# A change to a kernel

A Trainium2 kernel in Tile. Each change is traced through the code before it is run; then its result is given, and at the end why.

## The reference

~~~python
import math
import jax, jax.numpy as jnp
from jax import lax
import numpy as np
D_MODEL = 1024
BATCH = 1
SEQ = 1024
DEPTH = 2
N_META = 16
CHUNK = 64
N_PAD = (-N_META) % CHUNK
DN_HEADS = 4
DN_HEAD_DIM = 128
DN_WIDTH = DN_HEADS * DN_HEAD_DIM
SC_GROUPS = 4
SC_WIDTH = D_MODEL - DN_WIDTH
MIX_WIDTH = DN_WIDTH + SC_WIDTH
DN_CONV = 3
SC_CONV = 3
D_FF = ((-(-8 * D_MODEL // 3) + 255) // 256) * 256
RMS_EPS = 1e-6
L2_EPS = 1e-6
IN_SIZES = (3 * DN_WIDTH, DN_WIDTH, 2 * DN_HEADS, 2 * DN_HEADS, SC_WIDTH, SC_WIDTH, SC_WIDTH)
IN_WIDTH = 4 * DN_WIDTH + 4 * DN_HEADS + 3 * SC_WIDTH
kernel_name = "hymba_gdn_shortconv_encoder"
def rmsnorm(x, w):
    xf = x.astype(jnp.float32)
    y = xf * lax.rsqrt(jnp.mean(xf * xf, axis=-1, keepdims=True) + RMS_EPS)
    return (y * w.astype(jnp.float32)).astype(x.dtype)
def l2norm(x):
    xf = x.astype(jnp.float32)
    return xf * lax.rsqrt(jnp.sum(xf * xf, axis=-1, keepdims=True) + L2_EPS)
def depthwise_conv_centred(x, w):
    K, C = w.shape
    return lax.conv_general_dilated(
        x, w.astype(x.dtype)[:, None, :], window_strides=(1,),
        padding=[(K // 2, K // 2)], dimension_numbers=('NWC', 'WIO', 'NWC'),
        feature_group_count=C)
def chunk_gated_delta_rule(q, k, v, g, beta):
    Bsz, T, H, Dk = q.shape
    Dv = v.shape[-1]
    N = T // CHUNK
    def to_chunks(t):
        return jnp.swapaxes(t.reshape((Bsz, N, CHUNK) + t.shape[2:]), 2, 3)
    q = to_chunks(q) * (Dk ** -0.5)
    k = to_chunks(k)
    v = to_chunks(v)
    g = to_chunks(g)
    beta = to_chunks(beta)
    G = jnp.cumsum(g, axis=-1)
    incl = jnp.tril(jnp.ones((CHUNK, CHUNK), dtype=bool))
    strict = jnp.tril(jnp.ones((CHUNK, CHUNK), dtype=bool), -1)
    decay_mat = jnp.exp(jnp.where(incl, G[..., :, None] - G[..., None, :], -jnp.inf))
    kb = k * beta[..., None]
    vb = v * beta[..., None]
    M = jnp.where(strict, jnp.einsum('bnhid,bnhjd->bnhij', kb, k) * decay_mat, 0.0)
    A = M + jnp.eye(CHUNK, dtype=M.dtype)
    u = lax.linalg.triangular_solve(A, vb, left_side=True, lower=True, unit_diagonal=True)
    w = lax.linalg.triangular_solve(A, kb * jnp.exp(G)[..., None], left_side=True, lower=True,
                                    unit_diagonal=True)
    attn = jnp.einsum('bnhid,bnhjd->bnhij', q, k) * decay_mat
    q_dec = q * jnp.exp(G)[..., None]
    k_dec = k * jnp.exp(G[..., -1:] - G)[..., None]
    g_last = jnp.exp(G[..., -1])
    def step(S, inp):
        u_c, w_c, qd_c, kd_c, a_c, gl_c = inp
        v_new = u_c - jnp.einsum('bhcd,bhde->bhce', w_c, S)
        o = jnp.einsum('bhcd,bhde->bhce', qd_c, S) + jnp.einsum('bhij,bhje->bhie', a_c, v_new)
        S = S * gl_c[..., None, None] + jnp.einsum('bhcd,bhce->bhde', kd_c, v_new)
        return S, o
    S0 = jnp.zeros((Bsz, H, Dk, Dv), jnp.float32)
    xs = tuple(jnp.moveaxis(t, 1, 0) for t in (u, w, q_dec, k_dec, attn, g_last))
    _, o = lax.scan(step, S0, xs)
    o = jnp.transpose(o, (1, 0, 3, 2, 4))
    return o.reshape(Bsz, T, H, Dv)
def hybrid_mixer(h, w_in, conv_qkv_w, a_log, dt_bias, dn_norm_w, sc_conv_w, w_out):
    Bsz, L, _ = h.shape
    proj = h @ w_in.astype(h.dtype)
    idx = list(np.cumsum(IN_SIZES)[:-1])
    qkv, z, b_raw, a_raw, sc_b, sc_c, sc_h = jnp.split(proj, idx, axis=-1)
    qkv = jax.nn.silu(depthwise_conv_centred(qkv, conv_qkv_w))
    q, k, v = jnp.split(qkv, 3, axis=-1)
    q = l2norm(q.reshape(Bsz, L, DN_HEADS, DN_HEAD_DIM))
    k = l2norm(k.reshape(Bsz, L, DN_HEADS, DN_HEAD_DIM))
    v = v.reshape(Bsz, L, DN_HEADS, DN_HEAD_DIM).astype(jnp.float32)
    beta = jax.nn.sigmoid(b_raw.astype(jnp.float32)).reshape(Bsz, L, 2, DN_HEADS)
    g = -jnp.exp(a_log.astype(jnp.float32)) * jax.nn.softplus(
        a_raw.astype(jnp.float32).reshape(Bsz, L, 2, DN_HEADS) + dt_bias.astype(jnp.float32))
    def lpad(t):
        return jnp.pad(t, ((0, 0), (N_PAD, 0)) + ((0, 0),) * (t.ndim - 2))
    def flip(t):
        return jnp.flip(t, axis=1)
    qp, kp, vp, gp, bp = lpad(q), lpad(k), lpad(v), lpad(g), lpad(beta)
    o_fwd = chunk_gated_delta_rule(qp, kp, vp, gp[:, :, 0], bp[:, :, 0])
    o_bwd = flip(chunk_gated_delta_rule(flip(qp), flip(kp), flip(vp),
                                        flip(gp[:, :, 1]), flip(bp[:, :, 1])))
    o = (o_fwd + o_bwd)[:, N_PAD:]
    o = o * lax.rsqrt(jnp.mean(o * o, axis=-1, keepdims=True) + RMS_EPS)
    zf = z.astype(jnp.float32).reshape(Bsz, L, DN_HEADS, DN_HEAD_DIM)
    o = (o * dn_norm_w.astype(jnp.float32) * jax.nn.silu(zf)).reshape(Bsz, L, DN_WIDTH)
    o = o.astype(h.dtype)
    y_sc = sc_b * depthwise_conv_centred(sc_c * sc_h, sc_conv_w)
    mix = jnp.concatenate([o, y_sc], axis=-1)
    return mix @ w_out.astype(h.dtype)
def swiglu(h, w_gate_up, w_down):
    gate, up = jnp.split(h @ w_gate_up.astype(h.dtype), 2, axis=-1)
    return (jax.nn.silu(gate) * up) @ w_down.astype(h.dtype)
def setup_inputs(seed: int = 0) -> dict:
    key = jax.random.key(seed)
    ks = jax.random.split(key, 16)
    f32 = jnp.float32
    x = jax.random.normal(ks[0], (BATCH, SEQ, D_MODEL), f32)
    meta_tokens = jax.random.normal(ks[1], (N_META, D_MODEL), f32)
    norm1_w = 1.0 + 0.01 * jax.random.normal(ks[2], (DEPTH, D_MODEL), f32)
    w_in = jax.random.normal(ks[3], (DEPTH, D_MODEL, IN_WIDTH), f32) * D_MODEL ** -0.5
    conv_qkv_w = jax.random.normal(ks[4], (DEPTH, DN_CONV, 3 * DN_WIDTH), f32) * DN_CONV ** -0.5
    a_log = jnp.log(jax.random.uniform(ks[5], (DEPTH, 2, DN_HEADS), f32, minval=1.0, maxval=16.0))
    dt = jnp.exp(jax.random.uniform(ks[6], (DEPTH, 2, DN_HEADS), f32,
                                    minval=math.log(1e-3), maxval=math.log(1e-1)))
    dt_bias = dt + jnp.log(-jnp.expm1(-dt))
    dn_norm_w = 1.0 + 0.01 * jax.random.normal(ks[7], (DEPTH, DN_HEAD_DIM), f32)
    sc_conv_w = jax.random.normal(ks[8], (DEPTH, SC_CONV, SC_WIDTH), f32) * SC_CONV ** -0.5
    w_out = jax.random.normal(ks[9], (DEPTH, MIX_WIDTH, D_MODEL), f32) * MIX_WIDTH ** -0.5
    norm2_w = 1.0 + 0.01 * jax.random.normal(ks[10], (DEPTH, D_MODEL), f32)
    w_gate_up = jax.random.normal(ks[11], (DEPTH, D_MODEL, 2 * D_FF), f32) * D_MODEL ** -0.5
    w_down = jax.random.normal(ks[12], (DEPTH, D_FF, D_MODEL), f32) * D_FF ** -0.5
    final_norm_w = 1.0 + 0.01 * jax.random.normal(ks[13], (D_MODEL,), f32)
    return {"x": x, "meta_tokens": meta_tokens, "norm1_w": norm1_w, "w_in": w_in,
            "conv_qkv_w": conv_qkv_w, "a_log": a_log, "dt_bias": dt_bias,
            "dn_norm_w": dn_norm_w, "sc_conv_w": sc_conv_w, "w_out": w_out,
            "norm2_w": norm2_w, "w_gate_up": w_gate_up, "w_down": w_down,
            "final_norm_w": final_norm_w}
def reference(x, meta_tokens, norm1_w, w_in, conv_qkv_w, a_log, dt_bias, dn_norm_w,
              sc_conv_w, w_out, norm2_w, w_gate_up, w_down, final_norm_w):
    Bsz = x.shape[0]
    meta = jnp.broadcast_to(meta_tokens.astype(x.dtype)[None], (Bsz, N_META, D_MODEL))
    h = jnp.concatenate([meta, x], axis=1)
    for l in range(DEPTH):
        h = h + hybrid_mixer(rmsnorm(h, norm1_w[l]), w_in[l], conv_qkv_w[l], a_log[l],
                             dt_bias[l], dn_norm_w[l], sc_conv_w[l], w_out[l])
        h = h + swiglu(rmsnorm(h, norm2_w[l]), w_gate_up[l], w_down[l])
    h = rmsnorm(h, final_norm_w)
    return h[:, N_META:]
_drawn_inputs = setup_inputs
def setup_inputs(seed=0):
    import zlib
    import numpy as np
    out = dict(_drawn_inputs(seed))
    spreads = {}
    factors = {'meta_tokens': 2.865,
     'norm1_w': 3.116,
     'dn_norm_w': 8.0,
     'norm2_w': 6.153,
     'final_norm_w': 5.486}
    for name, (base, spread) in spreads.items():
        noise = np.random.default_rng([zlib.crc32(name.encode()), seed]).standard_normal(out[name].shape)
        drawn = base * np.exp(spread * noise) if base else spread * noise
        out[name] = __import__('jax').numpy.asarray(drawn.astype(out[name].dtype))
    for name, factor in factors.items():
        out[name] = (out[name] * factor).astype(out[name].dtype)
    return out
~~~

## The kernel

This version passes the check below. Parts that the changes do not touch are left out, as marked.

~~~python
from contextlib import ExitStack
import concourse.bass as bass
import concourse.tile as tile
from concourse import mybir
from concourse._compat import with_exitstack
F32 = mybir.dt.float32
F32R = mybir.dt.float32r
BF16 = mybir.dt.bfloat16
AF = mybir.ActivationFunctionType
ALU = mybir.AluOpType
DEPTH = 2
D = 1024
KT = 8
NMETA = 16
L = 1040
# ... lines 16 to 23 left out
P_L = 65
P_N1, P_N2, P_CV, P_SC, P_DN = 0, 8, 16, 52, 64
P_W = 2 * P_L + 8
FULL = [(0, 348), (348, 694), (694, 1040)]
# ... lines 28 to 32 left out
def trunk(ctx: ExitStack, tc: tile.TileContext, xT, w_in, w_ba, w_out, w_gu, w_dn,
          par_d, alog_d, dtb_d, cst_d, eye_d, out):
    nc = tc.nc
    sb = ctx.enter_context(tc.tile_pool(name="sb", bufs=1))
    wp = ctx.enter_context(tc.tile_pool(name="wp", bufs=3))
    dram = ctx.enter_context(tc.tile_pool(name="dram", bufs=1, space=bass.MemoryType.DRAM))
# ... lines 39 to 43 left out
    def big(tag, dt=F32):
        return sb.tile([128, 4, L], dt, tag=tag, name=nm(tag))
# ... lines 46 to 51 left out
    def bank(tag):
        return psp.tile([128, 512], F32, tag=tag, bufs={"acc": 3, "a": 1, "f": 2, "b": 2}[tag], name=nm("p" + tag))
    def pa():
        return bank("a")
    turn = [0]
    def pacc():
        return bank("acc")
    def pwide():
        turn[0] += 1
        return bank(("acc", "f", "acc", "f", "acc")[turn[0] % 5])
    def pfirst():
        turn[0] += 1
        return bank(("f", "f", "acc")[turn[0] % 3])
    dep = mybir.DependencyInfo(mybir.DependencyClass.Sync, mybir.DependencyReason.DATA)
    def after(ins, prev):
        if prev is not None:
            tc.add_manual_dep(ins.ins, prev.ins.name, dep, reason="order")
        return ins
    def at_prio(p):
        tc.cur_priority = p
    mm = nc.tensor.matmul
    act = nc.scalar.activation
    tt = nc.vector.tensor_tensor
# ... lines 75 to 77 left out
    dma = nc.sync.dma_start
    adma = nc.scalar.dma_start
    qdma = nc.gpsimd.dma_start
    par = sb.tile([128, P_W], F32, name="par")
    dma(par, par_d)
# ... lines 83 to 85 left out
    act(out=epsc, in_=ones[:, 0:1], func=AF.Copy, scale=EPS)
    spin = bank("a")
    [mm(spin[:, 0:128], ones, ones, start=True, stop=True) for _ in range(13)]
# ... lines 89 to 92 left out
    def wsplit(src, hi, lo, raw=None):
# ... lines 94 to 97 left out
        lastw[0] = act(out=hi, in_=raw[:, 0:kk, :], func=AF.Copy)
        lastw[1] = tt(out=lo, in0=raw[:, 0:kk, :], in1=hi.bitcast(F32), op=ALU.subtract)
    def wload(src, nk):
        res = []
        step = min(nk, WK)
        for k0 in range(0, nk, step):
# ... lines 104 to 107 left out
            for k in range(kk):
                res.append((hi[:, k, :], lo[:, k, :]))
        return res
    def dense_by_halves(ws, xs, chunks, evac, tags):
        banks = [bank(t) for t in tags]
        K = len(xs)
        for a in range(0, K, K // 2):
            for ps, (n0, n1) in zip(banks, chunks):
                for k in range(a, a + K // 2):
                    (wh, wl), (xh, xl) = ws[k], xs[k]
                    mm(ps[:, :n1 - n0], wh, xh[:, n0:n1], start=(k == 0), stop=False)
                    mm(ps[:, :n1 - n0], wh, xl[:, n0:n1], start=False, stop=False)
                    mm(ps[:, :n1 - n0], wl, xh[:, n0:n1], start=False, stop=(k == K - 1))
# ... lines 121 to 126 left out
    def dense(ws, xs, chunks, evac, pool=None):
        for (n0, n1) in chunks:
            n = n1 - n0
            ps = (pool or pacc)()
# ... lines 131 to 134 left out
            for k in range(K):
                (wh, wl), (xh, xl) = ws[k], xs[k]
                mm(ps[:, :n], wh, xh[:, n0:n1], start=(k == 0), stop=False)
                mm(ps[:, :n], wh, xl[:, n0:n1], start=False, stop=False)
                mm(ps[:, :n], wl, xh[:, n0:n1], start=False, stop=(k == K - 1))
# ... lines 140 to 153 left out
    def split_scaled(h, wcol, xh, xl):
        act(out=xh, in_=h, func=AF.Copy, scale=wcol)
        return stt(out=xl, in0=h, scalar=wcol, in1=xh.bitcast(F32), op0=ALU.mult, op1=ALU.subtract)
    def add_sq(h, ss, first, add=nc.vector.tensor_tensor, dve=False, prev=None):
        if first:
            after(act(out=ss, in_=h, func=AF.Square), prev)
        else:
            sq = c4k("sq")[:, 0:h.shape[1]]
            if dve:
                after(tt(out=sq, in0=h, in1=h, op=ALU.mult), prev)
            else:
                after(act(out=sq, in_=h, func=AF.Square), prev)
            add(out=ss, in0=ss, in1=sq, op=ALU.add)
    cols = {}
    spread = [None]
    def final_scale(parts):
        nt = sum(t.shape[1] for t in parts[0]) // 128
        ps = bank("a")
        for j in range(nt):
            for i, ts_ in enumerate(parts):
                t = ts_[j // 2][:, 128 * (j % 2):128 * (j % 2) + 128]
                mm(ps[:, j:j + 1], t, ones[:, 0:1], start=(i == 0), stop=(i == len(parts) - 1))
        r = sb.tile([128, 4], F32, tag="st", bufs=2, name=nm("rt"))[:, 0:nt]
        act(out=r, in_=ps[:, 0:nt], func=AF.Sqrt, scale=1.0 / D, bias=cols["eps"])
        nc.vector.reciprocal(out=r, in_=r)
        dg = t2k("dg")[:, 0:nt, :]
        spread[0] = tt(out=dg, in0=ident.unsqueeze(1).to_broadcast([128, nt, 128]), in1=r.unsqueeze(2).to_broadcast([128, nt, 128]), op=ALU.mult)
        bc = bank("b")
        for j in range(nt):
            mm(bc[:, 128 * j:128 * j + 128], ones, dg[:, j, :], start=True, stop=True)
        return bc[:, 0:128 * nt]
    def finish_bc(ss, n0, n1, dst, ps=None):
        e = (n1 - n0) // 4
        sums = ps is None
        ps = bank("a") if sums else ps
        for j in range(4 if sums else 0):
            mm(ps[32 * j:32 * j + 32, 0:e], ones[:, 0:32], ss[:, n0 + e * j:n0 + e * j + e], start=True, stop=True, skip_group_check=True)
# ... lines 191 to 199 left out
    def new_x(tags):
        (t0, t1, t2), r = tags
        A, B, C = big(t0, F32R), big(t1, F32R), big(t2, F32R)
        R = [row(r, F32R, 3) for _ in range(3)] + [row(r + "f", F32R)]
        return [(A[:, k, :], B[:, k, :]) for k in range(4)] + [(C[:, k, :], R[k]) for k in range(4)]
    x = new_x(S[0])
    h0 = [big(S[1][0][0]), big(S[1][0][1])]
    ss = row("rstd")
    hv = [h0[m // 4][:, m % 4, :] for m in range(KT)]
    lasts = []
    pre = {}
    for m in range(KT):
        cs = FULL if m == 0 else [(0, L)]
        for (n0, n1) in cs:
            dma(hv[m][:, n0:n1], xT[m][:, n0:n1])
            if n0 == 0 and m == 0:
                pre[4] = wload(w_in[0, 4], KT)
        for (n0, n1) in cs:
            lasts.append(split_scaled(hv[m][:, n0:n1], par[:, P_N1 + m:P_N1 + m + 1], x[m][0][:, n0:n1], x[m][1][:, n0:n1]))
        if m == 3:
            pre[5] = wload(w_in[0, 5], KT)
    fps = []
    def first_sums(m0):
        if m0 == 0:
            fps.append(bank("b"))
        for m in range(m0, m0 + 4):
            sq = c4k("sq")
# ... lines 227 to 232 stand in the diff
    ident = sb.tile([128, 128], F32, name="ident")
    utri = sb.tile([128, 128], F32, name="utri")
    ltri = sb.tile([128, 128], F32, name="ltri")
    sel = sb.tile([128, 36], F32, name="sel")
    misc = sb.tile([128, 1], F32, name="misc")
    dma(ident, cst_d[:, C_ID:C_ID + 128])
    dma(utri, cst_d[:, C_UT:C_UT + 128])
# ... lines 240 to 243 left out
    mask16 = misc[:, 0:1]
    cols["eps"] = epsc
    alog = sb.tile([128, 2, 8], F32, name="alog")
    dtb = sb.tile([128, 2, 8], F32, name="dtb")
    dma(alog, alog_d.partition_broadcast(128))
    dma(dtb, dtb_d.partition_broadcast(128))
    hsrc = xT
# ... lines 251 to 257 stand in the diff
        ochunks = TAIL if last else FULL
        q0 = 14 if last else 0
        qchunks = LATE if last else FULL
        def inproj(i, evac, pool=None, chunks=FULL):
            ws = pre.pop(i) if i in pre else wload(w_in[l, i], KT)
            dense(ws, x, chunks, evac, pool)
        def to_row(t):
            def f(ps, n0, n1):
                tt(out=t[:, n0:n1], in0=ps, in1=rstd[:, n0:n1], op=ALU.mult)
# ... lines 267 to 273 left out
        def conv(src, dst, wc, prev=None, a=0):
            b = a + 2 if a else 0
            after(act(out=dst[:, b:L], in_=src[:, b:L], func=AF.Copy, scale=pcol(wc + 1)), prev)
            stt(out=dst[:, max(b, 1):L], in0=src[:, max(b, 1) - 1:L - 1], scalar=pcol(wc), in1=dst[:, max(b, 1):L], op0=ALU.mult, op1=ALU.add)
            stt(out=dst[:, b:L - 1], in0=src[:, b + 1:L], scalar=pcol(wc + 2), in1=dst[:, b:L - 1], op0=ALU.mult, op1=ALU.add)
        szd = dram.tile([4, 128, L], F32, name=nm("szd"))
        yd = dram.tile([4, 128, L], F32, name=nm("yd"))
        vkd = dram.tile([9, 128, 2, 512], F32, name=nm("vkd"))
        qkd = dram.tile([9, 128, 512], F32, name=nm("qkd"))
        gd = dram.tile([72, 128], F32, name=nm("gd"))
        rnd = dram.tile([8, L], F32, name=nm("rnd"))
        od = dram.tile([9, 128, 512], F32, name=nm("od"))
        hd = dram.tile([KT, 128, L], F32, name=nm("hd"))
        m0d = dram.tile([2, 2, 4, 16, 16], F32, name=nm("m0d"))
        rsd = [dram.tile([4, 260], F32, name=nm("rsd")) for _ in range(2)]
        off = sb.tile([128, 2, 128], F32, tag="off", name=nm("off"))
# ... lines 290 to 324 stand in the diff
                ts(out=sv[0][:, 72 + 36 * d:108 + 36 * d].rearrange("p (c h) -> p c h", c=9), in0=psv[:, :, 0, 4 * d:4 * d + 4], scalar1=-1.0, scalar2=None, op0=ALU.mult)
            act(out=sv[1], in_=sv[0], func=AF.Abs)
            act(out=sv[1], in_=sv[1], func=AF.Exp, scale=-1.0)
            ts(out=sv[2], in0=sv[1], scalar1=2.0, scalar2=None, op0=ALU.add)
            nc.vector.reciprocal(out=sv[2], in_=sv[2])
            tt(out=sv[1], in0=sv[1], in1=sv[2], op=ALU.mult)
            tt(out=sv[2], in0=sv[1], in1=sv[1], op=ALU.mult)
            ts(out=sv[3], in0=sv[2], scalar1=1.0 / 17.0, scalar2=None, op0=ALU.mult)
            for q in (15, 13, 11, 9, 7, 5, 3):
                stt(out=sv[3], in0=sv[3], scalar=1.0 / q, in1=sv[2], op0=ALU.add, op1=ALU.mult)
            stt(out=sv[3], in0=sv[3], scalar=1.0, in1=sv[1], op0=ALU.add, op1=ALU.mult)
            ts(out=sv[0], in0=sv[0], scalar1=0.0, scalar2=None, op0=ALU.max)
            stt(out=sv[0], in0=sv[3], scalar=2.0, in1=sv[0], op0=ALU.mult, op1=ALU.add)
            nA = scr[:, 600:608]
            act(out=nA, in_=alog[:, l, :], func=AF.Exp)
            ts(out=nA, in0=nA, scalar1=-1.0, scalar2=None, op0=ALU.mult)
            for d in range(2):
                tt(out=g[:, d], in0=sv[0][:, 36 * d:36 * d + 36].rearrange("p (c h) -> p c h", c=9),
                   in1=nA[:, 4 * d:4 * d + 4].unsqueeze(1).to_broadcast([128, 9, 4]), op=ALU.mult)
                ts(out=g[:, d, 0, :], in0=g[:, d, 0, :], scalar1=mask16, scalar2=None, op0=ALU.mult)
            psG = bank("b")
            for d in range(2):
                mm(psG[:, 36 * d:36 * d + 36], (utri, ltri)[d], fl(g)[:, 36 * d:36 * d + 36], start=True, stop=True)
            mm(psG[:, 72:144], ones, fl(g), start=True, stop=True)
            ts(out=fl(negG), in0=psG[:, 0:72], scalar1=-1.0, scalar2=None, op0=ALU.mult)
            psT = bank("b")
            nc.tensor.transpose(psT[0:72, 0:128], fl(negG), ident)
            grows = gt[0:72, 2, 0:128]
            nc.vector.tensor_copy(grows, psT[0:72, 0:128])
            dma(gd, grows)
            tt(out=fl(nGb), in0=fl(negG), in1=sv[0][:, 72:144], op=ALU.subtract)
            act(out=fl(negE), in_=psG[:, 0:72], func=AF.Exp)
            ts(out=fl(negE), in0=fl(negE), scalar1=-1.0, scalar2=None, op0=ALU.mult)
            tt(out=fl(bkd), in0=psG[:, 72:144], in1=fl(nGb), op=ALU.add)
# ... lines 359 to 361 left out
        kq = {"q": big(Y[0][1]), "k": big(Y[0][0])}
        QT, KTt = kq["q"], kq["k"]
        if last:
            nc.gpsimd.memset(QT[:, :, 0:16], 0.0)
        def normalise(dst, l2, r):
# ... lines 367 to 369 left out
            for h in range(H):
                qdma(rnd[r + h].rearrange("(a c) -> a c", a=4), r4.rearrange("(a b) c -> a b c", b=32)[:, h, :])
            for h in range(H):
                bc = c4k("bc")
                qdma(bc, rnd[r + h].partition_broadcast(128))
                tt(out=dst[:, h, :], in0=dst[:, h, :], in1=bc, op=ALU.mult)
        B = [slice(32 * b, 32 * b + 32) for b in range(4)]
        def to_tokens(src, half, col, q, prev=None):
            s0 = 16 + 512 * half
            kt = t2k("kt").rearrange("p a b -> p (a b)")
            after(nc.vector.transpose(out=kt, in_=src[:, s0:s0 + 512]), prev)
            for a in range(4):
                q(vkd[1 + 4 * half:5 + 4 * half, :, col[0], col[1] + 32 * a:col[1] + 32 * a + 32].rearrange("c (b i) j -> i (c b) j", i=32),
                  kt[B[a]].rearrange("i (t j) -> i t j", j=32))
        def k_turn(h, half):
            if half is None:
                kt = t2k("kt")[:, :, 0:32]
                after(nc.vector.transpose(out=kt, in_=KTt[:, :, 0:32]), None)
                for a in range(4):
                    dma(vkd[0, 0:16, 1, :].rearrange("i (h a j) -> a i h j", h=4, a=4)[a], kt[32 * a:32 * a + 16])
            else:
                to_tokens(KTt[:, h, :], half, (1, 128 * h), dma)
        at0 = [sb.tile([16, 4, 16], F32, tag=f"at0{d}", name=nm("at0")) for d in range(2)]
        P0 = [sb.tile([16, 4, 16], F32, tag=f"P0{d}", name=nm("P0")) for d in range(2)]
        dirs0 = [0] if last else [0, 1]
        dtd = dram.tile([9, 2, 128, 512], F32, name=nm("dtd"))
        Pd, Pv = [], []
        Z0 = P0
        def span(c):
            return (16, 0) if c == 0 else (128, 16 + 128 * (c - 1))
        ptm = []
        def chunk_p(c):
            if not Pd:
                Pd.extend(sb.tile([128, 4 * L], F32, tag=f"P{d}", name=nm("P")) for d in range(2))
                Pv.extend(p[:, 0:4096].rearrange("p (q i) -> p q i", i=128) for p in Pd)
# ... lines 405 to 407 left out
            kk = bank("b").rearrange("p (h i) -> p h i", h=4)
            for h in range(H):
                mm(kk[0:n, h, 0:n], KTt[:, h, s0:s0 + n], KTt[:, h, s0:s0 + n], start=True, stop=True)
            for d in (dirs0 if c == 0 else (0, 1)):
                gr = ptm[(2 * c + d) % 8]
                qdma(gr[0:n, :, 0:n], gd[36 * d + 4 * c:36 * d + 4 * c + 4, 0:n].partition_broadcast(n))
                tt(out=gr[0:n, :, 0:n], in0=gr[0:n, :, 0:n], in1=off[0:n, d, 0:n].unsqueeze(1).to_broadcast([n, 4, n]), op=ALU.add)
# ... lines 415 to 417 left out
                dst = P0[d] if c == 0 else Pv[d][:, 4 * c - 4:4 * c, :]
# ... lines 419 to 423 left out
        def meta(d, mt):
            Wm, Zm, Tm = (mt[:, i] for i in range(3))
            qdma(m0d[d, 0].rearrange("h j i -> j h i"), P0[d])
            qdma(Wm, m0d[d, 0])
            qdma(Zm, eye_d[0:4, :, :][:, 0:16, 0:16])
            for s in (range(15, 0, -1) if d == 0 else range(0, 15)):
                r0, r1, a0, a1 = (0, s, s, 16) if d == 0 else (s + 1, 16, 0, s + 1)
                sh = [4, r1 - r0, a1 - a0]
                ptt(out=Tm[:, r0:r1, a0:a1], in0=Wm[:, r0:r1, s:s + 1].to_broadcast(sh), in1=Zm[:, s:s + 1, a0:a1].to_broadcast(sh), op=ALU.mult)
                ptt(out=Zm[:, r0:r1, a0:a1], in0=Zm[:, r0:r1, a0:a1], in1=Tm[:, r0:r1, a0:a1], op=ALU.subtract)
            qdma(m0d[d, 1], Zm)
            qdma(P0[d], m0d[d, 1].rearrange("h j i -> j h i"))
        def chunk_a(c):
            n, s0 = span(c)
            qk = bank("b").rearrange("p (h i) -> p h i", h=4)
            low(lambda: [mm(qk[0:n, h, 0:n], KTt[:, h, s0:s0 + n], QT[:, h, s0:s0 + n], start=True, stop=True) for h in range(H)])
            if c > 0:
                raw = t2k("qk")
                act(out=raw, in_=qk, func=AF.Copy)
# ... lines 443 to 451 left out
        def sub_start():
            nonlocal Tm
            tmp0.append(big(Y[0][2]))
            Tm = sb.tile([128, 2, 128], F32, tag="off", name=nm("Tm")).rearrange("p a b -> p (a b)")
            v = [tmp0[0][:, i, 0:1024] for i in range(4)]
            for d in range(2):
                W, Xi = (v[0], v[2]) if d == 0 else [c4k("x")[:, 0:1024] for _ in range(2)]
# ... lines 459 to 465 stand in the diff
            W, Xi = subs[d]
            prev = subs.get("end")
            for j in (range(0, 31) if d == 0 else range(31, 0, -1)):
                i0, i1, a0, a1 = (j + 1, 32, 0, j + 1) if d == 0 else (0, j, j, 32)
                sh = [128, i1 - i0, a1 - a0]
                t = Tm[:, 0:sh[1] * sh[2]].rearrange("p (a b) -> p a b", a=sh[1])
                after(tt(out=t, in0=W[:, i0:i1, j:j + 1].to_broadcast(sh), in1=Xi[:, j:j + 1, a0:a1].to_broadcast(sh), op=ALU.mult), prev)
                prev = None
                subs["end"] = tt(out=Xi[:, i0:i1, a0:a1], in0=Xi[:, i0:i1, a0:a1], in1=t, op=ALU.subtract)
        def invert(d):
            P_ = Pv[d]
            W, Xi = subs[d]
            tmp = tmp0[0] if d == 0 else big(Y[0][2])
# ... lines 479 to 482 left out
            for b in range(4):
                act(out=P_[B[b], :, B[b]], in_=ZB[B[b]], func=AF.Copy)
# ... lines 485 to 487 left out
            halves = [slice(0, 16), slice(16, 32)]
            def fb(c):
                return bank("fb"[d]).rearrange("p (q c) -> p q c", c=c)
            def first():
                for qs in halves:
                    ps = fb(32)
                    low(lambda: [mm(ps[B[s], q - qs.start, :], P_[B[f], q, B[s]], XB[B[f], q, :], start=True, stop=True, skip_group_check=True)
                                 for q in range(qs.start, qs.stop) for (f, s) in pairs])
                    for (f, s) in pairs:
                        act(out=QS[B[s], qs, :], in_=ps[B[s]], func=AF.Copy, scale=-1.0)
            def second():
                for qs in halves:
                    ps = fb(32)
                    low(lambda: [mm(ps[B[f], q - qs.start, :], QS[B[s], q, :], P_[B[s], q, B[s]], start=True, stop=True, skip_group_check=True)
                                 for q in range(qs.start, qs.stop) for (f, s) in pairs])
                    for (f, s) in pairs:
                        act(out=P_[B[f], qs, B[s]], in_=ps[B[f]], func=AF.Copy)
            def third():
                f, s = pairs[0]
                fo, so = 32 * (f % 2), 32 * (s % 2)
                for qs in halves:
                    ps = fb(32)
                    low(lambda: [mm(ps[B[s], q - qs.start, :], P_[B[s], q, B[s]], QS[B[s], q, :], start=True, stop=True) for q in range(qs.start, qs.stop)])
                    act(out=X64[B[s], qs, fo:fo + 32], in_=ps[B[s]], func=AF.Copy)
                    nc.vector.tensor_copy(X64[B[f], qs, fo:fo + 32], XB[B[f], qs, :])
                    nc.vector.tensor_copy(X64[B[s], qs, so:so + 32], XB[B[s], qs, :])
                    nc.vector.memset(X64[B[f], qs, so:so + 32], 0.0)
            F_, S_ = (slice(0, 64), slice(64, 128)) if d == 0 else (slice(64, 128), slice(0, 64))
            def merges(a, b):
                pa_, pb_ = (fb(64) if q is not None else None for q in (a, b))
                def products():
                    for q in range(8):
                        if a is not None:
                            mm(pa_[S_, q, :], P_[F_, 8 * a + q, S_], X64[F_, 8 * a + q, :], start=True, stop=True)
                        if b is not None:
                            mm(pb_[F_, q, :], X64[S_, 8 * b + q, :], P_[S_, 8 * b + q, S_], start=True, stop=True)
                low(products)
                if a is not None:
                    act(out=X64[S_, 8 * a:8 * a + 8, :], in_=pa_[S_], func=AF.Copy, scale=-1.0)
                if b is not None:
                    act(out=P_[F_, 8 * b:8 * b + 8, S_], in_=pb_[F_], func=AF.Copy)
# ... lines 529 to 531 left out
        def sums(which, q, sq_):
            if which not in l2s:
                l2s[which] = bank("f")
            for j, (n0, n1) in enumerate([(260 * j, 260 * j + 260) for j in range(4)]):
                mm(l2s[which][32 * j:32 * j + 32, :n1 - n0], sel[:, 3 - q:35 - q], sq_[:, n0:n1], start=(q == 0), stop=(q == 3), skip_group_check=True)
            if q == 3 and which == "k":
                normalise(KTt, l2s["k"], 4)
            elif q == 3:
                query_lengths(l2s["q"])
        def query_lengths(l2):
            r4 = t2k("r4").rearrange("p a b -> p (a b)")[:, 0:260]
            nc.vector.tensor_copy(r4, l2[:, 0:260])
            for h in range(H):
                qdma(rnd[h].rearrange("(a c) -> a c", a=4), r4.rearrange("(a b) c -> a b c", b=32)[:, h, :])
            rows = t2k("rows").rearrange("p a b -> p (a b)")[0:36, 0:128]
            nc.gpsimd.memset(rows, 0.0)
            for h in range(H):
                qdma(rows[9 * h:9 * h + 1, 0:16], rnd[h:h + 1, 0:16])
                qdma(rows[9 * h + 1:9 * h + 9, :], rnd[h, 16:L].rearrange("(c p) -> c p", p=128))
            def turn():
                ps = pa()
                low(lambda: nc.tensor.transpose(ps[:, 0:36], rows, ident[0:36, 0:36]))
                ts(out=g[:, 0].rearrange("p c h -> p h c"), in0=ps[:, 0:36].rearrange("p (h c) -> p h c", h=4), scalar1=HD * EPS, scalar2=HD * EPS * EPS, op0=ALU.mult, op1=ALU.add)
            jobs.append(turn)
        def lengths(which, q, row_, buf):
            b = 16 if last and which == "q" else 0
            act(out=row_[:, b:L], in_=row_[:, b:L], func=AF.Silu)
            act(out=buf, in_=row_, func=AF.Square)
            jobs.append(lambda: sums(which, q, buf))
# ... lines 561 to 573 stand in the diff
                if late:
                    after(tt(out=t, in0=t, in1=rstd, op=ALU.mult), lo)
                dst = (QT if i < 4 else KTt)[:, hh, :]
                conv(t, dst, P_CV + 3 * i, hi, q0 if i < 4 else 0)
                if i >= 4:
                    lengths("k", hh, dst, t)
            if l == 0 and pos == 0:
                held = convolved
                continue
            if l == 0 and pos == 1:
                pre[seq[2]] = wload(w_in[l, seq[2]], KT)
                held(*lastw)
            convolved()
            if pos == 2:
                g, negG, nGb, negE, gl, bkd = gates()
            nxt = seq[pos + 1] if pos < 7 else 8
            if nxt not in pre:
                pre[nxt] = wload(w_in[l, nxt], KT)
            if pos == 3:
# ... lines 593 to 602 left out
        def z_tile(m):
# ... lines 604 to 607 left out
            nc.gpsimd.tensor_scalar(out=t, in0=t, scalar1=pcol(P_DN), scalar2=1.0, op0=ALU.mult, op1=ALU.mult)
# ... lines 609 to 615 left out
        def v_store(i, v, c0):
            if c0 == 0:
                vm = t2k("vm")[:, 0, 0:32]
                nc.vector.transpose(out=vm, in_=v[:, 0:32])
                for a in range(4):
                    adma(vkd[0, 0:16, 0, 128 * i + 32 * a:128 * i + 32 * a + 32], vm[32 * a:32 * a + 16])
            else:
                to_tokens(v, c0 // 4, (0, 128 * i), adma)
        ca = [0, 1, 8, 2, 7, 3, 6, 4, 5]
        for i in range(4):
            t = trow()
            if i == 3:
                turns = [(0, None)] + [(h, half) for half in range(2) for h in range(H)]
# ... lines 629 to 638 left out
        def sc_tile(i):
            t0 = trow()
            inproj(16 + 3 * i, to_row(t0), chunks=qchunks)
            ptt(out=t0[:, q0:L], in0=t0[:, q0:L], in1=rstd[:, q0:L], op=ALU.mult)
# ... lines 643 to 654 left out
            else:
                ptt(out=t2[:, o0:L], in0=t2[:, o0:L], in1=rstd[:, o0:L], op=ALU.mult)
# ... lines 657 to 676 left out
        bk = [[bank("f"), bank("f")], [bank("b"), bank("b")]]
# ... lines 678 to 682 left out
        def scan_step(d, c, first, final):
# ... lines 684 to 694 left out
            dma(V[0:n].rearrange("p h e -> p (h e)"), vkd[c, 0:n, 0, :])
            if not final:
                dma(K[0:n].rearrange("p h e -> p (h e)"), vkd[c, 0:n, 1, :])
            if c > 0:
                dma(A.rearrange("p h e -> p (h e)"), qkd[c])
                dma(Dt.rearrange("p h e -> p (h e)"), dtd[c, d])
                Zs = [Pv[d][:, (c - 1) * 4 + h, :] for h in range(4)]
# ... lines 702 to 712 left out
            else:
                ks = b0
                for h in range(H):
                    mm(ks[0:n, h, :], KTt[:, h, s0:s0 + n], St[d][:, h, :], start=True, stop=True)
                r = vn
                for h in range(H):
                    stt(out=r[0:n, h, :], in0=ks[0:n, h, :], scalar=negE[0:n, d, c, h:h + 1], in1=V[0:n, h, :], op0=ALU.mult, op1=ALU.add)
            vr = b1
            for h in range(H):
                mm(vr[0:n, h, :], Zs[h], r[0:n, h, :], start=True, stop=True)
            if c > 0:
                tt(out=A, in0=A, in1=Dt, op=ALU.mult)
            if need_o and not first:
                qs = b0
                for h in range(H):
                    mm(qs[0:n, h, :], Qs[h], St[d][:, h, :], start=True, stop=True)
                if again and c > 0:
                    for h in range(H):
                        o_ = v4(ob)[0:n, h, :]
                        stt(out=o_, in0=qs[0:n, h, :], scalar=negE[0:n, d, c, h:h + 1], in1=o_, op0=ALU.mult, op1=ALU.subtract)
                else:
                    e = negE[0:n, d, c, :].unsqueeze(2).to_broadcast([n, 4, 128])
                    tt(out=(v4(ob) if again else Dt)[0:n], in0=qs[0:n], in1=e, op=ALU.mult)
            for h in range(H):
                if not final:
                    act(out=vs[0:n, h, :], in_=vr[0:n, h, :], func=AF.Copy, scale=bkd[0:n, d, c, h:h + 1])
            if need_o:
                act(out=vn[0:n], in_=vr[0:n], func=AF.Copy)
            if not final:
                su = b0
                for h in range(H):
                    mm(su[:, h, :], K[0:n, h, :], vs[0:n, h, :], start=True, stop=True)
            extra = None
            if c == 0 and d == 1:
                vr2 = b0
                for h in range(H):
                    mm(vr2[0:n, h, :], Z0[0][:, h, :], V[0:n, h, :], start=True, stop=True)
                extra = v4(vv[:, 512:1024])
                act(out=extra[0:n], in_=vr2[0:n], func=AF.Copy)
            if need_o:
                po = b1
                for h in range(H):
                    mm(po[0:n, h, :], As[h], vn[0:n, h, :], start=True, stop=extra is None, skip_group_check=True)
                    if extra is not None:
                        mm(po[0:n, h, :], at0[0][:, h, :], extra[0:n, h, :], start=False, stop=True, skip_group_check=True)
            if not final:
                for h in range(H):
                    if first:
                        nc.vector.tensor_copy(St[d][:, h, :], su[:, h, :])
                    else:
                        stt(out=St[d][:, h, :], in0=St[d][:, h, :], scalar=gl[:, d, c, h:h + 1], in1=su[:, h, :], op0=ALU.mult, op1=ALU.add)
            if need_o:
                pof = po[0:n].rearrange("p h e -> p (h e)")
                if not again:
                    done.add(c)
                    vf = vs.rearrange("p h e -> p (h e)")
                    if first:
                        act(out=vf, in_=pof, func=AF.Copy)
                    else:
                        tt(out=vf, in0=pof, in1=Dt.rearrange("p h e -> p (h e)"), op=ALU.subtract)
# ... lines 773 to 775 left out
        def finalize(c, n, s0, ob, pof):
# ... lines 777 to 779 left out
            tt(out=ob[0:n], in0=pof, in1=ob[0:n], op=ALU.subtract)
            pt = v4(pa())
            st = sb.tile([128, 4], F32, tag="st", bufs=2, name=nm("st"))
            for h in range(H):
                act(out=pt[0:n, h, :], in_=o[:, h, :], func=AF.Square, accum_out=st[0:n, h:h + 1])
            stt(out=st[0:n], in0=st[0:n], scalar=1.0 / HD, in1=g[0:n, 0, c, :], op0=ALU.mult, op1=ALU.add)
            act(out=st[0:n], in_=st[0:n], func=AF.Sqrt)
            nc.vector.reciprocal(out=st[0:n], in_=st[0:n])
            tt(out=o, in0=o, in1=st[0:n].unsqueeze(2).to_broadcast([n, 4, 128]), op=ALU.mult)
# ... lines 789 to 804 left out
        hr = [hb[m // 4][:, m % 4, :] for m in range(KT)]
# ... lines 806 to 837 left out
        for (n0, n1) in hcut[0] + hcut[1]:
# ... lines 839 to 842 left out
        def half(ap, z):
# ... lines 844 to 909 left out
        def prod(ps, w, t, j, first, stop=True):
# ... lines 911 to 1100 left out
        under = [[] for _ in UNITS]
# ... lines 1102 to 1109 left out
        for u in range(LEAD, len(UNITS)):
            under[u - LEAD].append(lambda u=u: w_unit(u))
        def down_begins(p):
# ... lines 1113 to 1116 left out
            elif p is p1_[1]:
                dw["B"] = flat(Y[0][2])
# ... lines 1119 to 1121 left out
            elif p is p1_[2]:
                dw["T", 1] = flat("P1", F32R)
# ... lines 1124 to 1126 left out
        for f in range(FT):
# ... lines 1128 to 1139 left out
            tt(out=s1t, in0=A21, in1=A22, op=ALU.add)
            tt(out=s2t, in0=s1t, in1=A11, op=ALU.subtract)
            W["S1"] = w_op(s1t)
            W["S2"] = w_op(s2t)
            tt(out=s2t, in0=A12, in1=s2t, op=ALU.subtract)
            tt(out=A21, in0=A11, in1=A21, op=ALU.subtract)
# ... lines 1146 to 1151 left out
            def p1(j):
                ps["a", j], ps["c", j], ps["b", j] = pbank(), pbank(), pbank()
                if f >= NE:
                    prod(ps["a", j], W["A11"], T["B11"], j, True)
                    act(out=part(u, 0, j), in_=pin(ps["a", j]), func=AF.Copy)
            def p5(j):
                prod(ps["c", j], W["S1"], T["T1"], j, True)
                tt(out=part(u, 1, j), in0=pin(ps["c", j]), in1=part(u, 0, j), op=ALU.add)
# ... lines 1160 to 1165 left out
            def gset(p, j):
                tt(out=part(g, 1, j), in0=pin(p), in1=part(u, 0, j), op=ALU.add)
            def gadd(p, j):
                tt(out=part(g, 1, j), in0=pin(p), in1=part(g, 1, j), op=ALU.add)
            def p7(j):
                prod(ps["b", j], W["S3"], T["T3"], j, False)
                tt(out=part(u, 1, j), in0=pin(ps["b", j]), in1=part(u, 1, j), op=ALU.add)
            def p2(j):
                if f >= NE:
                    prod(ps["a", j], W["A12"], T["B21"], j, False)
                    act(out=part(g, 0, j), in_=pin(ps["a", j]), func=AF.Copy)
            def p4(j):
                prod(ps["b", j], W["A22"], T["T4"], j, False)
                tt(out=part(u, 0, j), in0=pin(ps["b", j]), in1=part(u, 0, j), op=ALU.add)
# ... lines 1180 to 1195 left out
            if f < NP:
                tt(out=gv[:, 0:NB].rearrange("p (g e) -> p g e", g=2), in0=half(uv, 1), in1=half(uv, 0), op=ALU.subtract)
                dma(td[f], gv[:, 0:NB])
            s_under(f)
        hb = [big(X[0][0]), big(X[0][1])]
        hr = [hb[m // 4][:, m % 4, :] for m in range(KT)]
        ss = row("rstd")
        summed = {}
        def squares(q, z):
            v, sv = hx(q, z), half(ss[:, o0:L], z)
            if z not in summed:
                act(out=sv, in_=v, func=AF.Square)
            else:
                sq = c4k("sq")[:, 0:NB].rearrange("p (g e) -> p g e", g=2)
                act(out=sq, in_=v, func=AF.Square)
                tt(out=sv, in0=sv, in1=sq, op=ALU.add)
            summed[z] = True
        def weigh(v, q):
            act(out=v, in_=v, func=AF.Copy, scale=par[:, 2 * P_L + q:2 * P_L + q + 1])
        def split_next(q, z):
            xh, xl = (half(t[:, o0:L], z) for t in x[q])
            split_scaled(hx(q, z), par[:, (l + 1) * P_L + P_N1 + q:(l + 1) * P_L + P_N1 + q + 1], xh, xl)
        def next_rows(q):
            if q == 0:
                x.clear()
                A = big(Y[0][0], F32R)
# ... lines 1222 to 1225 left out
            else:
                B, C = big(Y[0][1], F32R), big(Y[0][2], F32R)
                x.extend((t[:, 2 * k, :], t[:, 2 * k + 1, :]) for t in (B, C) for k in range(2))
        def put(u, f, *a):
            under[u].append(lambda: f(*a))
        U1, U6, U7 = 4 * NU, 5 * NU, 6 * NU
        if not last:
# ... lines 1233 to 1243 left out
            for q in range(4):
                put(U6 + 9 + q, squares, q, 1)
                put(U6 + 9 + q, lambda q: dma(hd[q], hr[q]), q)
                put(U7 + 1 + 2 * q, squares, 4 + q, 1)
            put(U7 + 8, next_rows, 4)
            for q in range(4, KT):
# ... lines 1250 to 1258 left out
        def scaled(bc, pieces, rows=range(KT), prev=None):
            for m in rows[::2]:
                for q in (m, m + 1):
                    for i, (n0, n1) in enumerate(pieces):
                        v = hr[q][:, n0:n1]
                        after(tt(out=v, in0=bc[:, 256 * i:256 * i + 256], in1=v, op=ALU.mult), prev)
# ... lines 1265 to 1269 left out
        TO = {"P2": (0, 0, ALU.add), "P1": (0, 0, ALU.add), "P5": (1, 1, ALU.add), "P3": (0, 1, ALU.add),
              "P6": (0, 1, ALU.add), "P7": (1, 1, ALU.add), "P4": (1, 0, ALU.add)}
# ... lines 1272 to 1274 left out
        def products(u, ps, c0, c1, st, en):
            wh, wl = dw["w", u]
            for k in range(BLOCKS[UNITS[u][1]]):
                th, tl = t_slot(NP * (u // NU) + 3 * (u % NU // 4) + k)
                e = en and k == BLOCKS[UNITS[u][1]] - 1
                mm(ps, wh[:, k, :], th[:, c0:c1], start=st and k == 0, stop=False, skip_group_check=True)
                mm(ps, wh[:, k, :], tl[:, c0:c1], start=False, stop=False, skip_group_check=True)
                r = mm(ps, wl[:, k, :], th[:, c0:c1], start=False, stop=e, skip_group_check=True)
            return r
        for u, (p, b, m) in enumerate(UNITS):
            if b == 1 and p in FIRST:
                dh, z = FIRST[p]
                q = 4 * dh + m
                after(dma(hx(q, z), half(hd[q][:, o0:L], z)), unit_end)
            for fn in under[u]:
                fn()
            if p in ("P2", "P5", "P1") and b == 0:
                if u == 3 * NU:
                    first_banks = [TURN[(bn[0] + 1 + i) % 8] for i in range(3)]
                for j in range(NJ):
                    bks[m, j] = bank({"P5": ("b", "a", "b", "acc"), "P1": ("acc", "f", "acc", "f")}[p][m]) if last and p != "P2" else pbank()
            if last and p == "P4" and b >= 2:
                continue
            for j in range(NJ):
                ps = bks[m, j]
                unit_end = products(u, ps[:, :CW], CW * j, CW * j + CW, p in ("P2", "P5", "P1") and b == 0, b == NBK - 1)
                if b == NBK - 1:
                    dh, z, op = TO[p]
                    h = part(hr[4 * dh + m], z, j)
# ... lines 1304 to 1307 left out
        if not last:
            finish_bc(ss, 0, L, rsd[1])
            for q in range(4, KT):
                dma(hd[q], hr[q])
        else:
            bc = None
            middle = [(cut[1], cut[2])]
            for c in range(2):
                n0, n1 = cut[1] + 256 * c, cut[1] + 256 * c + 256
                for m in range(4):
                    q, v = 4 + m, hr[4 + m][:, n0:n1]
                    for b in range(2, NBK):
                        products(6 * NU + 4 * b + m, bks[m, 0][:, 256 * c:256 * c + 256], 256 * c, 256 * c + 256, False, b == NBK - 1)
                    prev = tt(out=v, in0=bks[m, 0][:, 256 * c:256 * c + 256], in1=v, op=ALU.add)
# ... lines 1322 to 1325 left out
                        act(out=sq, in_=v, func=AF.Square)
                    weigh(v, q)
                    if c == 1 and m == 2:
                        scaled(bc, middle, range(2), prev)
                if c == 1:
                    scaled(bc, middle, range(2, 6), prev)
                    b0 = bc
# ... lines 1333 to 1339 stand in the diff
    f = lambda n: np.asarray(inp[n], dtype=None)
    a = {}
    h = np.concatenate([f("meta_tokens"), f("x")[0]], axis=0)
    a["xT"] = np.ascontiguousarray(h.T).reshape(8, 128, L)
    def tiles(w, kt):
        d, k, m = w.shape
        return np.ascontiguousarray(w.reshape(d, kt, 128, m // 128, 128).transpose(0, 3, 2, 1, 4))
    wi = f("w_in")
    order = [wi[:, :, 0:2048]]
    for i in range(4):
        for base in (2576, 3088, 2064):
            order.append(wi[:, :, base + 128 * i:base + 128 * i + 128])
    a["w_in"] = tiles(np.concatenate(order, axis=2), 8)
    a["w_ba"] = np.ascontiguousarray(wi[:, :, 2048:2064].reshape(DEPTH, 8, 128, 16).transpose(0, 2, 1, 3))
# ... lines 1354 to 1357 left out
    par = np.zeros((128, P_W), np.float32)
    for l in range(DEPTH):
        o = l * P_L
        par[:, o + P_N1:o + P_N1 + 8] = f("norm1_w")[l].reshape(8, 128).T
        par[:, o + P_N2:o + P_N2 + 8] = f("norm2_w")[l].reshape(8, 128).T
        par[:, o + P_CV:o + P_CV + 36] = f("conv_qkv_w")[l].reshape(3, 12, 128).transpose(2, 1, 0).reshape(128, 36)
        par[:, o + P_SC:o + P_SC + 12] = f("sc_conv_w")[l].reshape(3, 4, 128).transpose(2, 1, 0).reshape(128, 12)
        par[:, o + P_DN] = f("dn_norm_w")[l]
    par[:, 2 * P_L:2 * P_L + 8] = f("final_norm_w").reshape(8, 128).T
    a["par"] = par
# ... lines 1368 to 1383 left out
def kernel(**inputs):
# ... lines 1385 to 1390 left out
    for name in _NAMES:
        arrays[f"in_{name}"] = lay[name]
        args.append(nc.dram_tensor(f"in_{name}", lay[name].shape, mybir.dt.from_np(lay[name].dtype), kind="ExternalInput").ap())
    args.append(nc.dram_tensor("out_0", (8, 128, 1024), F32, kind="ExternalOutput").ap())
# ... lines 1395 to 1399 left out
~~~

## The check

Each version is built for the chip and then run in the instruction-level simulator with its race detector on. The run must end, and the outputs must be finite and agree with the reference within bounds. A version can fail by a data race, a semaphore race, a deadlock, NaN or inf, wrong values, a read of memory that it has not written, or a refusal by the build. The simulator fills memory that was never written with NaN and refuses most reads of bytes that still belong to an earlier tile. Tile gives a tile its slot at its first write; tiles of one tag take their slots in the order in which the code first writes them, while other ready work may be reordered; a deadlock over slots is found when the kernel is built. The race detector takes semaphore waits and drains, with what follows from them, as order. Queue order serves between TensorE's matmuls and transposes, except in the row-tile case below; on another engine it does not order a compute instruction's write after an earlier compute instruction's read, whatever the distance. It also counts as data races, when nothing orders them, two engines on one PSUM bank and 32-partition quadrant, reads included; two matmuls from different row tiles of one tiling mode into one bank and quadrant; and two Pool instructions in which different Q7 cores both read or both write the same 16 partitions, the cores being counted from each operand's start partition. A wait on an engine's compute instruction covers its earlier compute instructions. Most reads of SBUF or PSUM bytes last written under another tensor's name are refused, padding included.

## Change 1, to the kernel above

~~~diff
--- before.py
+++ after.py
@@ -227,6 +227,7 @@
             act(out=sq, in_=hv[m], func=AF.Square)
             for j in range(4):
                 mm(fps[0][32 * j:32 * j + 32, 0:260], ones[:, 0:32], sq[:, 260 * j:260 * j + 260], start=(m == 0), stop=(m == KT - 1), skip_group_check=True)
+            gate_products(m)
         if m0 == 4:
             finish_bc(ss, 0, L, dram.tile([4, 260], F32, name=nm("rsd")), fps[0])
     jobs.extend([None, lambda: first_sums(0), lambda: first_sums(4)])
@@ -251,7 +252,7 @@
     for l in range(DEPTH):
         last = l == DEPTH - 1
         X, Y = S[l % 2], S[1 - l % 2]
-        pcol = lambda c: par[:, l * P_L + c:l * P_L + c + 1]
+        pcol = lambda c, n=1: par[:, l * P_L + c:l * P_L + c + n]
         rstd = ss
         base = tc.cur_priority
         o0 = 16 if last else 0
@@ -290,35 +291,39 @@
         dma(off.rearrange("p a b -> p (a b)"), cst_d[:, C_NF:C_NF + 256])
         gt = big("P0")
         wr = gt[:, 3, 0:128].rearrange("p (k m) -> p k m", k=8)
-        wb = big("P1", F32R)[:, 0, 0:256].rearrange("p (k m) -> p k m", k=8)
+        wb = gt[:, 3, 128:384].rearrange("p (k m) -> p k m", k=8)
+        gps = []
         def gate_weights():
-            dma(wr, w_ba[l])
-            act(out=wb[:, :, 0:16], in_=wr, func=AF.Copy)
-            tt(out=wb[:, :, 16:32], in0=wr, in1=wb[:, :, 0:16].bitcast(F32), op=ALU.subtract)
+            qdma(wr, w_ba[l])
+            nc.vector.memset(wb, 0.0)
+            tt(out=wb[:, :, 0:16], in0=wr, in1=pcol(P_N1, 8).unsqueeze(2).to_broadcast([128, 8, 16]), op=ALU.mult)
+        def by_chunk(t, j):
+            return t[:, 16:L].rearrange("p (c b i) -> p c b i", c=8, b=4)[:, :, j, :]
+        def gate_products(m):
+            if not gps:
+                gps.append(bank("a"))
+            st, en = m == 0, m == KT - 1
+            for j in (3, 2, 1, 0):
+                ended = mm(gps[0][32 * j:32 * j + 32, 0:256].rearrange("p (c i) -> p c i", c=8), wb[:, m, :], by_chunk(hv[m], j), start=st, stop=en, skip_group_check=True)
+            for k in range(KT if en else 0):
+                ended = after(mm(gps[0][0:32, 256:288], wb[:, k, :], hv[k][:, 0:32], start=k == 0, stop=k == KT - 1, skip_group_check=True), ended)
         def gates():
-            bat = gt[:, 0, :]
-            for (n0, n1) in FULL:
-                ps = pacc()
-                for k in range(KT):
-                    for j in range(2):
-                        mm(ps[0:32, :n1 - n0], wb[:, k, :], x[k][j][:, n0:n1], start=(k == 0 and j == 0), stop=(k == 7 and j == 1))
-                tt(out=bat[0:32, n0:n1], in0=ps[0:32, :n1 - n0], in1=rstd[0:32, n0:n1], op=ALU.mult)
-            scr = gt[:, 1, :]
+            bat, scr = gt[:, 0, :], gt[:, 1, :]
+            for j in range(4):
+                p = slice(32 * j, 32 * j + 32)
+                tt(out=bat[p, 0:256].rearrange("p (c i) -> p c i", c=8), in0=gps[0][p, 0:256].rearrange("p (c i) -> p c i", c=8), in1=by_chunk(rstd, j)[p], op=ALU.mult)
+            tt(out=bat[0:32, 256:288], in0=gps[0][0:32, 256:288], in1=rstd[0:32, 0:32], op=ALU.mult)
             turned = scr[:, 608:896].rearrange("p (c e) -> p c e", e=32)
-            tok = bat[0:32, 16:L].rearrange("p (c x) -> p c x", x=128)
             nc.vector.memset(turned[:, 0, :], 0.0)
-            nc.vector.transpose(out=turned[0:32, 0, :], in_=bat[0:32, 0:32])
-            for a in range(4):
-                nc.vector.transpose(out=turned[32 * a:32 * a + 32, 1:9, :], in_=tok[:, :, 32 * a:32 * a + 32])
-            psv = scr[:, 896:1040].rearrange("p (c e) -> p c e", e=16)
-            tt(out=psv, in0=turned[:, :, 0:16], in1=turned[:, :, 16:32], op=ALU.add)
+            nc.vector.transpose(out=turned[0:32, 0, :], in_=bat[0:32, 256:288])
+            nc.vector.transpose(out=scr[:, 640:896], in_=bat[:, 0:256])
             def small(n):
                 return sb.tile([128, 2, 9, 4], F32, tag=n, name=nm(n))
             def fl(t):
                 return t.rearrange("p a b c -> p (a b c)")
             g, negG, nGb, negE, gl, bkd = (small(n) for n in ("g", "negG", "nGb", "negE", "gl", "bkd"))
             sv = [scr[:, 144 * i:144 * i + 144] for i in range(4)]
-            psv = scr[:, 896:1040].rearrange("p (c q e) -> p c q e", c=9, q=2)
+            psv = turned[:, :, 0:16].rearrange("p c (q e) -> p c q e", q=2)
             for d in range(2):
                 tt(out=sv[0][:, 36 * d:36 * d + 36].rearrange("p (c h) -> p c h", c=9), in0=psv[:, :, 1, 4 * d:4 * d + 4],
                    in1=dtb[:, l, 4 * d:4 * d + 4].unsqueeze(1).to_broadcast([128, 9, 4]), op=ALU.add)
@@ -459,7 +464,10 @@
                 W, Xi, dg = (t.rearrange("p (a b) -> p a b", a=32) for t in (W, Xi, v[3 - 2 * d]))
                 dma(Xi, eye_d)
                 for b in range(4):
-                    act(out=dg[B[b]], in_=Pv[d][B[b], :, B[b]], func=AF.Copy)
+                    if d == 0:
+                        act(out=dg[B[b]], in_=Pv[d][B[b], :, B[b]], func=AF.Copy)
+                    else:
+                        nc.gpsimd.tensor_copy(dg[B[b]], Pv[d][B[b], :, B[b]])
                 nc.vector.transpose(out=W, in_=dg.rearrange("p q i -> p i q"))
                 subs[d] = W, Xi
         def substitute(d):
@@ -561,13 +569,16 @@
         seq = (4, 5, 6, 7, 0, 1, 2, 3)
         for pos, i in enumerate(seq):
             hh = pos % 4
+            if pos == 0:
+                gate_weights()
             if pos == 2:
-                gate_weights()
                 evp[0] = base - 60000
             t = trow()
             late = pos < (2, 1)[l]
             if l > 0 and pos == 0:
                 dense_by_halves(wload(w_in[l, i], KT), x, FULL, to_row_late(t), first_banks)
+                for m in range(KT):
+                    gate_products(m)
             else:
                 inproj(i, to_row_late(t) if late else to_row(t), pfirst if l == 0 and pos == 1 else None, qchunks if i < 4 else FULL)
             def convolved(hi=None, lo=None, i=i, hh=hh, t=t, late=late):
@@ -1333,7 +1344,7 @@
                 bc = final_scale([[ss[:, n0:n1]], [sq]])
             scaled(b0, middle, range(6, 8), spread[0])
             scaled(bc, [(n0, n1)])
-        hsrc = hd
+        hsrc, hv = hd, hr
 _NAMES = ["xT", "w_in", "w_ba", "w_out", "w_gu", "w_dn", "par", "alog", "dtb", "cst", "eye"]
 def layout(**inp):
     import numpy as np
~~~

### Trace

1. The hunks in order.
 - `first_sums` calls `gate_products(m)` after each square.
 - `pcol` gains a width `n`.
 - The gate block is rewritten. `wb` moves from tag P1 to `gt[:, 3, 128:384]` in F32, and `wr` is loaded by `qdma`. Products take raw `hv` into one bank of tag "a", and `gates()` turns them with one wide transpose.
 - In `sub_start`, the d = 1 diagonal copy goes to `nc.gpsimd`.
 - `gate_weights()` moves to pos 0, and layer 1 calls `gate_products` after `dense_by_halves`.
 - `hv` becomes `hr` at the layer's end.

2. Is everything defined when `first_sums` runs? It is a job, and layer 0's jobs list begins `[None, first_sums(0), first_sums(4)]`. The popping lines in `dense` are left out. Jobs are defined before the layer loop, and `gate_weights()` now precedes the first `inproj`. `gate_products` and `gps` are names of `trunk`, bound before pos 0, so the late lookup finds them.

3. Weights. `wr` is [128,8,16] in columns 0:128 of row 3, and `wb` is [128,8,32] in 128:384. The two are disjoint and fit in 1040. `memset(wb, 0.0)` fills all 32 columns, then `tt` overwrites 0:16 with `wr` times `pcol(P_N1, 8)`, which is [128,8] broadcast to [128,8,16]. Columns 16:32 stay zero, so every stationary byte is written. Scaling the weight by norm1 and the result by `rstd` equals projecting the normed row. Both operands are F32, so dropping the hi/lo split loses no term.

4. Products. For m = 0, j = 3: output partitions 96:128, columns 0:256, `start` true. The moving operand `by_chunk(hv[0], 3)` is [128,8,32], covering tokens 16+128c+96+i. For m = 4, `start` and `stop` are both false. For m = 7, `stop` is true and j ends at 0.
 Do the starts clear one another? The Trainium skill's PSUM page says that a first matmul clears the bits over the bank times the quadrants it writes. Each j owns one quadrant, so they do not.
 The extra group at 256:288 lies in quadrant 0 and starts with k = 0, which clears that quadrant's bits. Each of its matmuls is chained by `after(..., ended)` to the j = 0, m = 7 product, so the first group has finished adding and its data stays. All operands use 128 rows, so only column tiles differ and no row-tile conflict arises.

5. Tag "a" has one buffer, held from `first_sums(0)` to `gates()` at pos 2. Who else asks for it meanwhile? `finish_bc` there receives `fps[0]`, so it takes no bank. `pacc`, `pfirst` and `pwide` use acc and f; `sums` uses f; `psG` and `psT` use b. In layer 1 the earlier `finish_bc(ss, 0, L, rsd[1])`, and any "a" among `first_banks`, precede the first gate product and are evacuated without it. `turn()` with `pa()` comes with the query rows, after `gates()`. No cycle appears.

6. Evacuation. Slice p = 32j:32j+32 is used for `bat`, PSUM and `rstd` alike, so the start quadrants agree, and only one input is in PSUM. `bat[32j+e, 32c+i]` is gate e of token 16+128c+32j+i. A blockwise transpose gives `scr[32j+i, 640+32c+e]`, which is `turned[:, c+1, e]` because `turned` begins at 608. Chunk 0 takes `bat[0:32, 256:288]`, which holds tokens 0:32. Its other partitions are zeroed by the memset, and `mask16` still masks g.
 `psv` now reads `turned[:, :, 0:16]` as (q e) with e = 8, giving b then a, as before. `sv` ends at 576 and `nA` is 600:608, so neither touches 608:896.

7. Lifetime of `hv`. In layer 0, `h0` shares tags with `KTt` and `QT`. `KTt` is first written by a conv whose input was multiplied by `rstd`, and `rstd` follows `first_sums(4)`. In layer 1, `hv` is layer 0's second `hr`, with final h in it: `weigh` and `scaled` are called only in the last layer's branch. Its tags X[0][0] and X[0][1] are `KTt` and `QT` of layer 1.
 Here lies a suspicion: `nc.gpsimd.memset(QT[:, :, 0:16], 0.0)` stands before the gate products that read `hr[4..7]`. The memset must wait until hb[1] is released, which needs those products. They need `wb`, hence `qdma(wr, w_ba[l])` on the same engine. Is that a cycle? The load does not depend on QT, and ready work may pass the waiting memset. The P0 slot is freed by layer 0, and `dense_by_halves` reads only x and weights. QT's other writers come at pos 4. The graph has no cycle, and the old bytes stay owned by hb[1] until read.

8. `KTt` in layer 1 is written by `convolved()` at pos 0, placed after `for m in range(KT): gate_products(m)`. That order is a plain reuse of the slot.

9. The Pool copy. `dg[B[b]]` and `Pv[1][B[b], :, B[b]]` are both [32,32,32] F32 in SBUF, legal for the engine. d = 1 writes `v[1]`; d = 0 uses `v[0]`, `v[2]`, `v[3]`, so nothing overlaps.
 Counting cores from the start partition, b = 1 puts cores 0 and 1 on partitions 32:64, where a 128-partition Pool operation would use cores 2 and 3. The four copies touch disjoint partitions. The DVE transpose waits for all four, and a later Pool operation fed by a DVE evacuation after that transpose is ordered behind them. An earlier wide Pool operation may be ordered through the chain to `Pv`'s writers, and those lines are left out. No printed Pool instruction touches `dg`'s or `Pv`'s bytes unordered. The point stays a residual risk.

10. Space: `wb` leaves P1 and sits inside `gt`, so nothing grows.

11. Weighing. Arithmetic, layout, PSUM groups and slots all close. The riskiest new access is the late read of `hr` by layer 1's gate products, closed by their standing before `convolved()` and by QT's memset having to await the release. Next comes the quadrant-offset Pool copy, a possible data race. The forecast is a pass.

Verdict before the run: it passes the check (chance of passing: 69 in 100).

### Result

The version passed the check. It also gave the right result on a Trainium2 chip.

## Why change 1 passed

A near version gave wrong values:

~~~text
output 0 (1, 1024, 1024): relative error 9.260e-02 (under 2e-2 is asked for); farthest at (0, 18, 923): -9.757965087890625 for -2.8731651306152344
~~~

From that version to this one:

~~~diff
--- before.py
+++ after.py
@@ -304,7 +304,8 @@
                 gps.append(bank("a"))
             st, en = m == 0, m == KT - 1
-            for j in range(4):
-                mm(gps[0][32 * j:32 * j + 32, 0:256].rearrange("p (c i) -> p c i", c=8), wb[:, m, :], by_chunk(hv[m], j), start=st, stop=en, skip_group_check=True)
-            mm(gps[0][0:32, 256:288], wb[:, m, :], hv[m][:, 0:32], start=st, stop=en, skip_group_check=True)
+            for j in (3, 2, 1, 0):
+                ended = mm(gps[0][32 * j:32 * j + 32, 0:256].rearrange("p (c i) -> p c i", c=8), wb[:, m, :], by_chunk(hv[m], j), start=st, stop=en, skip_group_check=True)
+            for k in range(KT if en else 0):
+                ended = after(mm(gps[0][0:32, 256:288], wb[:, k, :], hv[k][:, 0:32], start=k == 0, stop=k == KT - 1, skip_group_check=True), ended)
         def gates():
             bat, scr = gt[:, 0, :], gt[:, 1, :]
@@ -391,7 +392,7 @@
                 after(nc.vector.transpose(out=kt, in_=KTt[:, :, 0:32]), None)
                 for a in range(4):
-                    qdma(vkd[0, 0:16, 1, :].rearrange("i (h a j) -> a i h j", h=4, a=4)[a], kt[32 * a:32 * a + 16])
-            else:
-                to_tokens(KTt[:, h, :], half, (1, 128 * h), qdma)
+                    dma(vkd[0, 0:16, 1, :].rearrange("i (h a j) -> a i h j", h=4, a=4)[a], kt[32 * a:32 * a + 16])
+            else:
+                to_tokens(KTt[:, h, :], half, (1, 128 * h), dma)
         at0 = [sb.tile([16, 4, 16], F32, tag=f"at0{d}", name=nm("at0")) for d in range(2)]
         P0 = [sb.tile([16, 4, 16], F32, tag=f"P0{d}", name=nm("P0")) for d in range(2)]
@@ -464,5 +465,8 @@
                 dma(Xi, eye_d)
                 for b in range(4):
-                    act(out=dg[B[b]], in_=Pv[d][B[b], :, B[b]], func=AF.Copy)
+                    if d == 0:
+                        act(out=dg[B[b]], in_=Pv[d][B[b], :, B[b]], func=AF.Copy)
+                    else:
+                        nc.gpsimd.tensor_copy(dg[B[b]], Pv[d][B[b], :, B[b]])
                 nc.vector.transpose(out=W, in_=dg.rearrange("p q i -> p i q"))
                 subs[d] = W, Xi
~~~

The easiest place to break was `gps[0]`, where two accumulation groups share partitions 0:32 of one bank. The rule is on the skill's PSUM page: a matmul with `first_mm` clears the has_written bits over the whole 2 KiB bank on the quadrants it writes, and a matmul onto a clear bit overwrites.

In the near version, at m = 0, the product into columns 256:288 came after the j = 0 product with `start=st`, both on quadrant 0. It cleared the bits of columns 0:256 there, so the m = 1 product overwrote the m = 0 partial sum. Tokens 16+128c+i, i from 0 to 31, then lost one eighth of the contraction in their gates. The message fits: finite values, relative error 9.260e-02, farthest at (0, 18, 923), in layer position 34, which is c = 0, i = 18. That the worst element falls there agrees with the cause but does not prove it, since the delta rule spreads errors.

Here `for k in range(KT if en else 0):` opens the second group only at m = 7, and `after(..., ended)` holds it behind the j = 0 product, so the late clear costs nothing: the data stays. The other differing lines, the `dma` queue and the Pool copy, only move work.

The trace in hindsight. Step 4 decided it: it names the shared quadrant, the clearing and the `after` chain that puts the second group last. Step 9 rested on left-out lines for earlier wide Pool operations, and step 2 on the unseen popping of jobs; step 5 did not see `TURN`, from which `first_banks` takes its tags, nor the left-out evacuation lines of `dense_by_halves`. The pass settles these for the check, and the stated chip result shows right values there. Step 11 ranked the `hr` read as riskiest, whereas the near version broke at step 4's place.

To carry over. When a change puts two accumulation groups in one PSUM bank and quadrant, check that no `start=True` of one is issued between the first and last matmul of the other, even on disjoint columns.
